# A change to a kernel

A Trainium2 kernel in raw Bass. Each change is traced through the code before it is run; then its result is given, and at the end why.

## The inputs

From the reference program:

~~~python
D_MODEL = 1024
BATCH = 1
SEQ = 1024
DEPTH = 1
DEC_BATCH = 8
DEC_SEQ = 4
PAST_LEN = 4096
PAGE_SIZE = 128
MLA_HEADS = 16
QK_NOPE = 64
QK_ROPE = 32
V_HEAD = 64
Q_LORA = 384
KV_LORA = 256
ROPE_THETA = 10000.0
Q_BLOCK = 128
ATTN_SCALE = (QK_NOPE + QK_ROPE) ** -0.5
SSM_EXPAND = 2
D_INNER = SSM_EXPAND * D_MODEL
SSM_HEADDIM = 64
SSM_HEADS = D_INNER // SSM_HEADDIM
SSM_GROUPS = 4
SSM_STATE = 128
CONV_WIDTH = 4
CONV_DIM = D_INNER + 2 * SSM_GROUPS * SSM_STATE
SSD_CHUNK = 256
D_FF = ((8 * D_MODEL // 3 + 255) // 256) * 256
ALPHA = (2.0 * DEPTH) ** 0.25
BETA = (8.0 * DEPTH) ** -0.25
IN_SPLITS = (Q_LORA, KV_LORA, QK_ROPE, D_INNER, CONV_DIM, SSM_HEADS, 2 * D_MODEL)
IN_OFFSETS = tuple(sum(IN_SPLITS[:i + 1]) for i in range(len(IN_SPLITS) - 1))
D_IN_PROJ = sum(IN_SPLITS)
kernel_name = "hybrid_mla_ssd_gated_deepnorm_step"
~~~

The reference program's inputs, by name, type and shape:

~~~text
x_prompt: float32 [1, 1024, 1024]
x_sample: float32 [8, 4, 1024]
cache_ckv: float32 [1, 320, 128, 256]
cache_kpe: float32 [1, 320, 128, 32]
state_ssm: float32 [1, 8, 32, 64, 128]
state_conv: float32 [1, 8, 3, 3072]
page_table: int32 [8, 32]
w_in: float32 [1, 1024, 7872]
b_gate: float32 [1, 2048]
q_norm_g: float32 [1, 384]
kv_norm_g: float32 [1, 256]
w_uq: float32 [1, 384, 1536]
w_ukv: float32 [1, 256, 2048]
conv_w: float32 [1, 4, 3072]
conv_b: float32 [1, 3072]
dt_bias: float32 [1, 32]
a_log: float32 [1, 32]
d_skip: float32 [1, 32]
ssm_norm_g: float32 [1, 2048]
w_branch_a: float32 [1, 1024, 1024]
w_branch_b: float32 [1, 2048, 1024]
w_out: float32 [1, 1024, 1024]
ln1_g: float32 [1, 1024]
ln1_b: float32 [1, 1024]
w_ffn_gate: float32 [1, 1024, 2816]
w_ffn_up: float32 [1, 1024, 2816]
w_ffn_down: float32 [1, 2816, 1024]
ln2_g: float32 [1, 1024]
ln2_b: float32 [1, 1024]
~~~

## The kernel

This version passes the check below. Parts that the changes do not touch are left out, as marked.

~~~python
from contextlib import ExitStack, contextmanager
import math
import numpy as np
import concourse.bass as bass
from concourse import mybir
F32 = mybir.dt.float32
F32R = mybir.dt.float32r
BF16 = mybir.dt.bfloat16
I32 = mybir.dt.int32
ALU = mybir.AluOpType
ACT = mybir.ActivationFunctionType
AX = mybir.AxisListType.X
P = 128
# ... lines 14 to 22 left out
DI, SH, SP_, SG, SN = 2048, 32, 64, 4, 128
CONV, CW = DI + 2 * SG * SN, 4
# ... lines 25 to 37 left out
        self.sem, self.n, self.loops = sem, 0, []
# ... lines 39 to 43 left out
    def adds(self, by):
        self.n += by
        return by
    def next(self, by=1):
        self.n += by
        return self.value()
# ... lines 50 to 72 left out
LEAD = 6
UNITS = {1: 6, 2: 18, 3: 74, 4: 74, 5: 74, 6: 74}
TOTAL_UNITS = 74 + 6 * 4 + 8 + 6 * (FF // 256)
def constants():
# ... lines 77 to 82 left out
    c = {"ident": np.eye(P), "ones": np.ones((P, P))}
# ... lines 84 to 91 left out
    c["after"] = np.where(at[None, :] <= at[:, None], 0.0, -1e30)
# ... lines 93 to 103 left out
    names = ["ident", "ones", "causal", "causal_s", "same_s", "after", "spread", "eighth", "batch", "newkeys", "fold"]
# ... lines 105 to 114 left out
def build(nc, a, o, stop=99, debug=None):
    sems = {}
    taken = {"yt_full0": ("x_full0", 48), "yt_full1": ("x_full1", 32), "gt_full0": ("st_full", 48),
# ... lines 118 to 133 left out
             "qk_hi": ("qn_hi", 3), "qk_lo": ("relu_ready", 36), "inv_done": ("cb_read", 36), "squares_added": ("bf_ready", 2), "tile_read": ("bt_read", 36), "uk_turned": ("norm_rooted", 2), "uk_ready": ("norm_inverted", 2), "lat_ready": ("norm_row", 6),
             "qlat_ready": ("norm_read", 6), "tok_ready": ("prod_ready", 32)}
    def sem(name):
        if name in taken:
            return sem(taken[name][0])
        if name not in sems:
            sems[name] = nc.alloc_semaphore(name)
        return sems[name]
# ... lines 142 to 153 left out
        if debug is not None and name in debug:
# ... lines 155 to 180 left out
    def const(name):
        at, n = where[name]
        return cst[:, at:at + n]
    ident, ones = const("ident"), const("ones")
    V_GATE, V_QN, V_KVN, V_SSM, V_L1G, V_L1B, V_L2G, V_L2B, V_END = 0, 16, 19, 21, 37, 45, 53, 61, 69
    ps = nc.alloc_psum_tensor("ps", [P, 8, 512], F32)
# ... lines 187 to 199 left out
    d_v = scratch("d_v", [HEADS, P, SEQ // P * VH])
    d_kr = scratch("d_kr", [ROPE, TOK])
    d_kvs = scratch("d_kvs", [KL, NS])
    d_small = scratch("d_small", [SH, TOK])
    d_y = scratch("d_y", [DI, TOK])
    d_att = scratch("d_att", [HEADS * VH, TOK])
    d_acum = scratch("d_acum", [SH, TOK])
    d_x = scratch("d_x", [D_MODEL, TOK])
    w_in = a["w_in"][0]
    w_uq, w_ukv = a["w_uq"][0], a["w_ukv"][0]
    w_a, w_b, w_o = a["w_branch_a"][0], a["w_branch_b"][0], a["w_out"][0]
    w_g, w_u, w_d = a["w_ffn_gate"][0], a["w_ffn_up"][0], a["w_ffn_down"][0]
    ar = Arena(floor)
    xst = [ar(f"xst{b}", [P, D_MODEL]) for b in range(4)]
    rows = ar("rows", [V_END, P])
    drow = ar("drow", [DI // P, 2])
    drow2 = ar("drow2", [DI // P, P])
    ar = Arena(floor)
    small = ar("small", [P, TOK])
    cq = ar("cq", [P, 3, TOK])
    ckv = ar("ckv", [P, 2, TOK])
    qn_hi, qn_lo = ar("qn_hi", [P, 3, TOK], F32R), ar("qn_lo", [P, 3, TOK], F32R)
    kn_hi, kn_lo = ar("kn_hi", [P, 2, TOK], F32R), ar("kn_lo", [P, 2, TOK], F32R)
    rope_t = ar("rope_t", [P, 2, TOK])
    sq = ar("sq", [P, 2, TOK])
    rs = ar("rs", [P, 2, TOK])
    tokst = [sq[:, b, 0:KL + ROPE] for b in range(2)]
    qh = [cq[:, 0], cq[:, 1]]
    kvh = [ckv[:, b, 0:SEQ] for b in range(2)]
    rot, qr = rs[:, 1], [rs[:, 0], ar("qr1", [P, TOK])]
    nstat, ninv = ar("nstat", [P, TOK // TS]), ar("ninv", [P, TOK // TS])
    vst = [t.rearrange("p a n -> p (a n)")[:, 0:4 * 512].rearrange("p (h a n) -> p h a n", h=4, n=VH) for t in (cq[:, 0:2], sq[:, :])]
    R2 = P
    SET_USES = 15
    VBANK = (2, 6, 5, 7)
    R0, R1 = NOPE, QH
    low = floor - 2 * 64 * (-(-KT * TOK * 4 // 64))
    HG = SH // SG
    at_conv = floor + 6 * 64 * (-(-TOK * 4 // 64))
    NCONV = CONV // P
    ar = Arena(floor)
    dt_, acs, dte, cdb = (ar(n, [P, 9, SH]) for n in ("dt_", "acs", "dte", "cdb"))
    cdp = ar("cdp", [P, DI // P, NB])
    at_z = ar.at
    dtr = ar("dtr", [SH, TOK])
    act_ = ar("act_", [SH, TOK])
    hb = ar("hb", [P, 2, SH])
    da, sp_u, sp_z, sp_w, sp_p = (ar(n, [P, 9, SH]) for n in ("da", "sp_u", "sp_z", "sp_w", "sp_p"))
    assert ar.at <= at_conv
    ar = Arena(at_conv)
    at_st = ar.at
    st = ar("st", [CW + 1 + NB * (CW - 1), CONV])
    at_cw = ar.at
    cw = ar("cw", [P, NCONV, CW + 1 + NB * (CW - 1)])
    xraw = [ar(f"xraw{b}", [P, CW - 1 + TOK]) for b in range(2)]
    xs7 = [ar(f"xs7{b}", [P, NB, CW - 1 + NT]) for b in range(2)]
    at_cv = ar.at
    cv = [ar(f"cv{b}", [P, TOK]) for b in range(2)]
    at_so = ar.at
    so = [ar(f"so{b}", [P, TOK]) for b in range(2)]
    at_ccol = ar.at
    ccol = ar("ccol", [P, NCONV, (NB + 1) * (CW - 1)])
    at_crow = ar.at
    crow = ar("crow", [(NB + 1) * (CW - 1), CONV])
    at_xo = ar.at
    xo = ar("xo", [P, 4, TOK])
    SETS, NEWS = 3, 4
    s_x, s_b, s_c, s_a = {}, {}, {}, {}
    def load_set(l, n):
        s_x[l], s_b[l], s_c[l] = ar(f"s_x{l}", [P, 4, n]), ar(f"s_b{l}", [P, n]), ar(f"s_c{l}", [P, n])
        s_a[l] = ar(f"s_a{l}", [P, HG, n])
    ar = Arena(at_z)
    zo = [ar(f"zo{b}", [P, TOK]) for b in range(2)]
    load_set(0, P)
# ... lines 274 to 279 stand in the diff
    s_e[0], s_g[0] = ar("s_e0", [P, HG, P]), ar("s_g0", [P, HG, P])
    s_xd[0], s_xe[0] = ar("s_xd0", [P, HG, SP_]), ar("s_xe0", [P, HG, SP_])
    assert ar.at <= at_cw
    ar = Arena(at_cw)
    s_g[1], s_xd[1] = ar("s_g1", [P, HG, P]), ar("s_xd1", [P, HG, SP_])
    s_y[0], s_y[1] = ar("s_y0", [P, 4, P]), ar("s_y1", [P, 4, P])
    assert ar.at <= at_cv
    ar = Arena(at_cv)
    s_e[1] = ar("s_e1", [P, HG, P])
    s_u = [ar(f"s_u{b}", [2 * NS, 2 * P]) for b in range(2)]
    UPD = ((0, 2, 0), (NS, 6, 0), (0, 2, P), (NS, 6, P))
    assert ar.at <= at_so
    ar = Arena(at_so)
    s_new = [ar(f"s_new{b}", [P, 4, P]) for b in range(NEWS)]
    assert ar.at <= at_ccol
    ar = Arena(at_ccol)
    s_xe[1] = ar("s_xe1", [P, HG, SP_])
    assert ar.at <= at_crow
    ar = Arena(at_crow)
    s_in = [ar(f"s_in{b}", [P, 4, P]) for b in range(NEWS)]
    s_it = ar("s_it", [P, 4, P])
    stout = ar("stout", [P, 4, P])
    assert ar.at <= at_xo
    ar = Arena(at_xo)
    load_set(1, P)
    load_set(2, P)
    state = ar("state", [P, HG, SP_])
    ar = Arena(low)
    QG = NB * HEADS
    HT = HEADS * NT
    kvb = [ar("kvb0", [P, NPG, KL]), None]
    kpb = [ar("kpb0", [P, NPG, ROPE]), None]
    at_wkv = ar.at
    wkv = ar("wkv", [P, 2, HEADS * P])
    at_kvt = ar.at
    kvt = ar("kvt", [P, 2, NPG, P])
    kpt = ar("kpt", [P, NPG // 4, P])
    qall = ar("qall", [P, NB, 3, HT])
    kns = ar("kns", [P, 2, NS])
    krs = ar("krs", [P, NS])
    kts = ar("kts", [P, KL])
    pgi, pgf = ar("pgi", [P, NB], I32), ar("pgf", [P, 2, NB])
    pgx = ar("pgx", [P, 2, NB], mybir.dt.uint32)
    qcur = [ar(f"qcur{b}", [P, 6, HT]) for b in range(2)]
    mx5, rowsum5 = ar("mx5", [P, 5]), ar("rowsum5", [P, 5])
    mrow, nrow, nshift, nmax, total, ri_ = (ar(n, [P, 1]) for n in ("mrow", "nrow", "nshift", "nmax", "total", "ri_"))
    snew = ar("snew", [HT, NS])
    at_g = ar.at
    kvb[1], kpb[1] = ar("kvb1", [P, NPG, KL]), ar("kpb1", [P, NPG, ROPE])
    NBK = NPG // 2
    prb = ar("prb", [P, NBK + 1, P])
    at_prt = ar.at + 704
    ar = Arena(at_prt)
    prt = ar("prt", [P, NBK + 1, P])
    oseq = ar("oseq", [P, NB, KL])
    ar = Arena(at_kvt)
    olat = ar("olat", [P, 2, HEADS, NS])
    oats = ar("oats", [P, HEADS // 2, NS])
    qb, kb, vb = [], [], []
    ar = Arena(low)
    for pp in range(2):
        qk = ar if pp else Arena(base)
        qb.append([qk(f"qb{pp}{h}", [QH, SEQ]) for h in range(2)])
        kb.append([qk(f"kb{pp}{h}", [QH, SEQ]) for h in range(2)])
        if pp == 1:
            at_split = ar.at
# ... lines 346 to 352 stand in the diff
    qs = ar("qs", [NOPE, HEADS, NS])
    qps = ar("qps", [ROPE, HEADS, NS])
    assert ar.at <= at_kvt + 2 * NPG * P * 4
    ar = Arena(at_g)
    pr = [[ar(f"pr{G}{i}", [P, (4 * G + 4 - i // 2) * P]) for i in range(8)] for G in range(2)]
    ptb = [[ar(f"ptb{slot}{h}", [P, 512]) for h in range(2)] for slot in range(2)]
    att = ar("att", [P, SEQ])
    rowmax, negmax, rowsum, rowinv = (ar(n, [P, 16]) for n in ("rowmax", "negmax", "rowsum", "rowinv"))
    NQ = SEQ // P
    qkh, qkl = [], []
    for pp, homes in enumerate(((at_whi, at_ukt), (at_split, ar.at))):
        ars = [Arena(at) for at in homes]
        qkh.append([[ars[h](f"{t}h{pp}{h}", [QH, SEQ], F32R) for t in "qk"] for h in range(2)])
        qkl.append([[ars[h](f"{t}l{pp}{h}", [QH, SEQ], F32R) for t in "qk"] for h in range(2)])
    ar = Arena(low)
    yt = [ar(f"yt{b}", [P, TOK]) for b in range(2)]
    gt = [ar(f"gt{b}", [P, TOK]) for b in range(2)]
    yz = ar("yz", [P, 4, TOK])
    assert ar.at <= at_wkv
    ahi, alo = ar("ahi", [P, KT, TOK], F32R), ar("alo", [P, KT, TOK], F32R)
    mm = ar("mm", [P, KT, TOK])
    assert ar.at >= at_g
    assert ar.at + 3 * TOK * 4 <= at_prt
    srow, sq2, murow, rsrow = ar("srow", [P, TOK]), ar("sq2", [P, 2, TOK]), ar("murow", [P, TOK]), ar("rsrow", [P, TOK])
    stat, inv = ar("stat", [P, TOK // TS]), ar("inv", [P, TOK // TS])
    at_part = ar.at
    part, gnorm = ar("part", [P, TOK]), [rsrow, ar("gnorm1", [P, TOK])]
    ar = Arena(low)
    fhi, flo = ar("fhi", [P, 4, TOK], F32R), ar("flo", [P, 4, TOK], F32R)
    ar = Arena(at_part)
    gain, offset = ar("gain", [P, D_MODEL]), ar("offset", [P, D_MODEL])
    moments, halves = ar("moments", [P, 9, 2]), ar("halves", [P, 9, 2, 6])
    deviation, factor = ar("deviation", [P, 9]), ar("factor", [P, 9])
    sq4 = [sq2[:, 0], sq2[:, 1], srow[:, :], murow[:, :]]
    fg = [sq2[:, 0], sq2[:, 1]]
    ff = [srow, rsrow]
    ytok = [Arena(low + 34048 + b * 4096)(f"ytok{b}", [P, D_MODEL]) for b in range(9)]
# ... lines 390 to 396 stand in the diff
        return bank, f"third_free{min(bank, 2)}"
    def step_of(g, c):
        return 9 * g + c, (9 * g + c) % 2, (8 * g + c) % SETS if c < 8 else SETS, P if c < 8 else NS
    block = nc.Block()
    o_ckv = [o["ckv_prompt"][0, 0], o["ckv_sample"][0].rearrange("b t c -> (b t) c")]
    o_kpe = [o["kpe_prompt"][0, 0], o["kpe_sample"][0].rearrange("b t c -> (b t) c")]
    ctx = ExitStack()
    ctx.enter_context(block)
    @block.sync
    def _(sp):
        k = Counts()
        for name, by in credit.items():
            sp.sem_inc(sem(name), by)
        first = where["ones"][0] + where["ones"][1]
        sp.dma_start(cst[:, 0:first], a["table"][:, 0:first]).then_inc(sem("ident_full"), 16)
        unit = [0]
        def weights(pieces):
            s = unit[0] % RAW
            if unit[0] >= RAW:
                sp.wait_ge(sem("unit_split"), k["unit_split"].next())
            for view, src in pieces:
                sp.dma_start(view(raw[:, s]), src).then_inc(sem(f"raw_full{s}"), k[f"raw_full{s}"].adds(16))
            unit[0] += 1
        def columns(n):
            return lambda r: r.rearrange("p (k n) -> p k n", n=n)
        def tile_of(w, col, n=P):
            return w[:, bass.ds(col, n)].rearrange("(k p) n -> p k n", p=P)
        def x_tile(t):
            src = a["x_prompt"][0, t * P:(t + 1) * P, :] if t < 8 else a["x_sample"].rearrange("b t d -> (b t) d")
            sp.dma_start(xst[t % 4][0:src.shape[0], :], src).then_inc(sem(f"x_full{t % 4}"), k[f"x_full{t % 4}"].adds(16))
        weights([(columns(P), tile_of(w_in, C_KV))])
        for t in range(3):
            x_tile(t)
        weights([(columns(P), tile_of(w_in, C_KV + P))])
        x_tile(3)
        for name, at, n in (("b_gate", V_GATE, 16), ("q_norm_g", V_QN, 3), ("kv_norm_g", V_KVN, 2),
                            ("ssm_norm_g", V_SSM, 16), ("ln1_g", V_L1G, 8), ("ln1_b", V_L1B, 8),
                            ("ln2_g", V_L2G, 8), ("ln2_b", V_L2B, 8)):
            sp.dma_start(rows[at:at + n, :], a[name][0].rearrange("(n p) -> n p", p=P)).then_inc(sem("rows_full"), 16)
        sp.dma_start(drow[:, :], a["d_skip"][0].rearrange("(n p) -> n p", p=2)).then_inc(sem("rows_full"), 16)
        for t in range(4, 9):
            sp.wait_ge(sem("x_turned"), k["x_turned"].next())
            x_tile(t)
        def small_unit():
            def part(j):
                return lambda r: r.rearrange("p (k n) -> p k n", n=P)[:, :, 32 * j:32 * j + 32]
            weights([(part(0), tile_of(w_in, C_DT, 32)), (part(1), tile_of(w_in, C_DT, 32)),
                     (part(2), tile_of(w_in, C_PE, 32))] +
                    [(lambda r, h=h: part(3)(r)[:, :, 16 * h:16 * h + 16], tile_of(w_in, C_PE + 16 * (1 - h), 16)) for h in range(2)])
        for j in range(3):
            weights([(columns(P), tile_of(w_in, C_Q + j * P))])
        small_unit()
        sp.dma_start(cst[:, first:], a["table"][:, first:]).then_inc(sem("cst_full"), 16)
        for j, (r0, r1) in enumerate(((0, R1), (R0, R2))):
            sp.dma_start(rope_t[r0:r1, j, :], a["rope"][j, r0:r1, :]).then_inc(sem("rope_full"), k["rope_full"].adds(16))
        with looped(sp, 2, {k["unit_split"]: 4} | {k[f"raw_full{s}"]: 16 for s in range(RAW)}) as i:
            for j in range(4):
                weights([(lambda r: r[:, 0:3 * 2 * QH].rearrange("p (k n) -> p k n", k=3),
                          tile_of(w_uq, (i * 4 + j) * 2 * QH, 2 * QH))])
        unit[0] += 4
        for j in range(4):
            weights([(columns(512), tile_of(w_ukv, j * 512, 512))])
        if stop < 3:
            return
        sp.wait_ge(sem("unit_done"), 14)
        sp.dma_start(st[0:CW, :], a["conv_w"][0]).then_inc(sem("st_full"), 16)
        sp.dma_start(st[CW:CW + 1, :], a["conv_b"]).then_inc(sem("st_full"), 16)
        sp.dma_start(st[CW + 1:, :], a["state_conv"][0].rearrange("b t c -> (b t) c")).then_inc(sem("st_full"), 16)
        def unit_of(n):
            if n < NCONV:
                weights([(columns(P), tile_of(w_in, C_XBC + (n + DI // P) % NCONV * P))])
            else:
                weights([(columns(P), tile_of(w_in, (C_Z if n < NCONV + 16 else C_G - DI) + (n - NCONV) * P))])
        for n in range(6):
# ... lines 471 to 480 left out
        def step(g, c):
# ... lines 482 to 488 left out
            for dst, src in ((s_x[l][:, :, 0:n], d_xbc[bass.ds(g * 512, 512), at].rearrange("(j p) n -> p j n", p=P)),
                             (s_b[l][:, 0:n], d_xbc[bass.ds(g * P + DI, P), at]),
                             (s_c[l][:, 0:n], d_xbc[bass.ds(g * P + DI + SG * SN, P), at]),
                             (s_a[l][:, :, 0:n], d_acum[bass.ds(g * HG, HG), at].partition_broadcast(P))):
                sp.dma_start(dst, src).then_inc(sem(f"step_full{l}"), k[f"step_full{l}"].adds(16))
        def old_state(g, q):
            if 8 * g + q >= NEWS:
                sp.wait_ge(sem("new_out"), 8 * g + q - NEWS + 1)
# ... lines 497 to 515 left out
        for i in range(LEAD):
# ... lines 517 to 519 left out
        for g in range(SG):
            for c in range(8):
# ... lines 522 to 527 left out
                elif g < SG - 1:
# ... lines 529 to 576 left out
                sp.wait_ge(sem("s_ready"), k["s_ready"].next(16))
# ... lines 578 to 596 left out
        sp.wait_ge(sem("s_ready"), k["s_ready"].next(16))
# ... lines 598 to 645 left out
    def _(pool):
# ... lines 647 to 718 left out
        for i in range(LEAD):
# ... lines 720 to 722 left out
        for g in range(SG):
# ... lines 724 to 727 left out
            for q in range(8):
                if third_with(g, q):
                    third()
                if q == 5 and g < SG - 1:
# ... lines 732 to 764 left out
        pool.wait_ge(sem("s_ready"), HEADS * NQ)
# ... lines 766 to 777 left out
    def _(pe):
# ... lines 779 to 785 left out
        def turn_x(t):
# ... lines 787 to 789 left out
            for j in range(KT):
                last = pe.transpose(x_banks(t)[:, j], xst[t % 4][0:n, j * P:(j + 1) * P], ident[0:n, 0:n])
# ... lines 792 to 816 left out
        pe.transpose(ps[:, 6, 0:V_END], rows[:, :], ident[0:V_END, 0:V_END])
        pe.wait_ge(sem("drow_wide"), 1)
        pe.transpose(ps[:, 6, 128:144], drow2[:, :], ident[0:16, 0:16]).then_inc(sem("vecs_turned"), 1)
# ... lines 820 to 856 left out
        def norm_rows(c):
# ... lines 858 to 861 left out
            for t in range(CH // TS):
                at = c * (CH // TS) + t
                last = pe.matmul(ps[:, 7 - c % 2, t * TS:(t + 1) * TS], ninv[0:TS, at:at + 1].broadcast_to([TS, P]), ident[0:TS, 0:TS],
# ... lines 865 to 881 left out
        def key_tile(i):
# ... lines 883 to 889 left out
            for j in range(2):
                pe.transpose(ps[0:n, 6 + i % 2, j * P:(j + 1) * P], ckv[:, j, i * P:i * P + n], ident[:, :])
            last = pe.transpose(ps[0:n, 6 + i % 2, KL:KL + ROPE], small[R0:R1, i * P:i * P + n], ident[R0:R1, R0:R1])
# ... lines 893 to 926 left out
        for v in range(2):
            for j in range(NCONV // 2):
                n = CW + 1 + NB * (CW - 1)
                last = pe.transpose(ps[:, 6 + v, j * n:(j + 1) * n], st[:, (v * 12 + j) * P:(v * 12 + j + 1) * P],
                                    ident[0:n, 0:n])
# ... lines 932 to 938 left out
        for i in range(9):
            n = P if i < 8 else NS
            last = pe.transpose(ps[0:n, 6, i * SH:(i + 1) * SH], dtr[:, i * P:i * P + n], ident[0:SH, 0:SH])
# ... lines 942 to 945 left out
        pe.matmul(ps[:, 7, 0:256], const("causal"), flat(da), start=True, stop=True)
        pe.matmul(ps[0:NS, 7, 256:288], const("causal_s")[0:NS], da[0:NS, 8], start=True, stop=True)
        pe.matmul(ps[:, 6, 0:256], ones, flat(da), start=True, stop=True)
        last = pe.matmul(ps[0:NS, 6, 256:288], const("same_s")[0:NS], da[0:NS, 8], start=True, stop=True)
# ... lines 950 to 952 left out
        for i in range(8):
            last = pe.matmul(ps[0:SH, 7 - i // 4, i % 4 * P:(i % 4 + 1) * P], da[:, i, :], const("causal"), start=True, stop=True)
# ... lines 955 to 957 left out
        last = pe.matmul(ps[0:SH, 7, 0:NS], da[0:NS, 8, :], const("causal_s")[0:NS], start=True, stop=True)
# ... lines 959 to 961 left out
        spread = const("spread")
# ... lines 963 to 971 left out
        def third():
# ... lines 973 to 978 left out
            if t >= LEAD - 1:
# ... lines 980 to 989 left out
        def ssm_pre(g, c):
# ... lines 991 to 998 left out
            for j in range(4):
                pe.transpose(ps[0:n, XT, j * P:(j + 1) * P], s_x[l][:, j, 0:n], ident)
            pe.transpose(ps[0:n, BC, 0:P], s_b[l][:, 0:n], ident)
            pe.matmul(ps[0:n, BC, P:P + n], s_b[l][:, 0:n], s_c[l][:, 0:n], start=True, stop=True).then_inc(sem("pre_ready"), k["pre_ready"].adds(1))
        def ssm_main(g, c):
# ... lines 1004 to 1007 left out
            elif g:
                pe.wait_ge(sem("new_out"), k["new_out"].next())
# ... lines 1010 to 1022 left out
        def old_state(q):
            pe.wait_ge(sem(f"si_full{q % NEWS}"), k[f"si_full{q % NEWS}"].next(16))
            for j in range(4):
                last = pe.transpose(ps[:, IT, j * P:(j + 1) * P], s_in[q % NEWS][:, j], ident)
            last.then_inc(sem("it_turned"), k["it_turned"].adds(1))
        def ssm_samples(g):
            _, b, _, _ = step_of(g, 8)
            pe.wait_ge(sem("state_ready"), k["state_ready"].next())
            for j in range(4):
                last = pe.transpose(ps[:, PR, j * P:(j + 1) * P], state[:, 2 * j:2 * j + 2].rearrange("p h q -> p (h q)"), ident)
# ... lines 1033 to 1042 left out
            for q in range(NB):
# ... lines 1044 to 1055 left out
                if q:
                    pe.wait_ge(sem("new_out"), k["new_out"].next())
# ... lines 1058 to 1063 left out
                if q == 5 and g < SG - 1:
                    ssm_pre(g + 1, 0)
        def turn_conv_rows(i):
# ... lines 1067 to 1071 left out
            for j in range(4):
                last = pe.transpose(ps[0:(NB + 1) * (CW - 1), 6 + i % 2, j * P:(j + 1) * P], ccol[:, i * 4 + j, :], ident)
            last.then_inc(sem("crow_turned"), k["crow_turned"].adds(1))
        for i in range(LEAD):
            if i == 3:
                ssm_pre(0, 0)
            elif i == LEAD - 1:
# ... lines 1079 to 1084 left out
        for g in range(SG):
# ... lines 1086 to 1095 left out
        pe.wait_ge(sem("xd_ready"), k["xd_ready"].next())
        pe.wait_ge(sem("kr_full"), k["kr_full"].next(96))
        pe.wait_ge(sem("bf_ready"), k["bf_ready"].next(2))
        def scores(pp, G, i, whole=False):
            q, h, b = 4 * G + 3 - i // 2, i % 2, i % 2
            if G == 0 and i == 0 and not whole:
                pe.wait_ge(sem(f"head_full{pp}"), k[f"head_full{pp}"].next(32))
                pe.wait_ge(sem("qk_lo"), k["qk_lo"].next(4))
            first_bank = 2 * b + (i // 2 % 2 if G == 0 else 0)
            pe.wait_ge(sem(f"s_read{b}"), k[f"s_read{b}"].held() - (1 if G == 0 and i >= 2 else 0))
            length = (q + 1) * P
            for c in range(0, length, 512):
                w = min(512, length - c)
                bank = ps[:, first_bank + c // 512, 0:w]
                if whole:
                    pe.matmul(bank, qb[pp][h][:, q * P:(q + 1) * P], kb[pp][h][:, c:c + w], start=True, stop=True)
                else:
                    (qh_, kh), (ql, kl) = qkh[pp][h], qkl[pp][h]
                    for part, (x, y) in enumerate(((qh_, kh), (qh_, kl), (ql, kh))):
                        pe.matmul(bank, x[:, q * P:(q + 1) * P], y[:, c:c + w], start=part == 0, stop=part == 2)
            at = q * P
            last = pe.matmul(ps[:, first_bank + at // 512, at % 512:at % 512 + P], ident_b[:, :], after_b[:, :], start=False, stop=True,
                             skip_group_check=True)
            last.then_inc(sem("s_ready"), k["s_ready"].adds(1))
        def turn_probs(G, kb_):
            c0 = max(kb_ - 4 * G, 0)
            if kb_ >= 4 * G:
                pe.wait_ge(sem("n_ready"), k["n_ready"].next(2))
            for h in range(2):
                pe.wait_ge(sem(f"pt_read{h}"), k[f"pt_read{h}"].held())
                for c in range(c0, 4):
                    last = pe.transpose(ps[:, 4 + h, c * P:(c + 1) * P], pr[G][2 * (3 - c) + h][:, kb_ * P:(kb_ + 1) * P], ident)
                last.then_inc(sem(f"t_ready{h}"), k[f"t_ready{h}"].adds(1))
        def weigh(pp, G, kb_):
            c0 = max(kb_ - 4 * G, 0)
            first = kb_ == 4 * G + 3
            if first:
                pe.wait_ge(sem(f"o_read{G}"), k[f"o_read{G}"].held())
            for h in range(2):
                last = pe.matmul(ps[64 * h:64 * h + 64, 6 + G, c0 * P:512], vb[pp][h][:, kb_, :], ptb[kb_ % 2][h][:, c0 * P:512],
                                 start=first, stop=kb_ == 0, skip_group_check=True)
            if kb_ == 0:
                last.then_inc(sem("o_ready"), k["o_ready"].adds(1))
        def later_rows(pp, final=False):
            for i in range(8):
                scores(pp, 1, i, final)
                if i % 2 == 0:
                    turn_probs(0, 3 - i // 2)
                    if i:
                        weigh(pp, 0, 4 - i // 2)
                    elif not final:
                        weigh(1 - pp, 1, 0)
        def earlier_rows(pp, more=True):
            for i in range(8):
                if more:
                    scores(1 - pp, 0, i)
                turn_probs(1, 7 - i)
                if not more and stop >= 6:
                    turn_key_weights(i)
                if i:
                    weigh(pp, 1, 8 - i)
                else:
                    weigh(pp, 0, 0)
        def turn_key_weights(i):
            if i == 0:
                pe.wait_ge(sem("late_full"), k["late_full"].next(96))
                for b in range(2):
                    pe.wait_ge(sem(f"s_read{b}"), k[f"s_read{b}"].same())
            if i >= 4:
                pe.wait_ge(sem("uk_ready"), k["uk_ready"].next())
            for h in range(2 * i, 2 * i + 2):
                for j in range(2):
                    last = pe.transpose(ps[0:NOPE, i % 4, (h % 2 * 2 + j) * P:(h % 2 * 2 + j + 1) * P], wkv[:, j, h * P:h * P + NOPE], ident)
            last.then_inc(sem("uk_turned"), k["uk_turned"].adds(1))
        per_two = {k["s_ready"]: 32, k["n_ready"]: 32, k["o_ready"]: 4} | {k["qk_lo"]: 8} | pairs(k, {"head_full": 32, "s_read": 16, "pt_read": 24,
                   "t_ready": 24, "o_read": 2})
        for i in range(8):
            scores(0, 0, i, True)
        pe.wait_ge(sem("head_full0"), k["head_full0"].next(32))
        pe.wait_ge(sem("bt_read"), k["bt_read"].next())
        pe.wait_ge(sem("cb_read"), k["cb_read"].next())
        pe.wait_ge(sem("y_out"), k["y_out"].next())
        pe.wait_ge(sem("new_out"), k["new_out"].next())
        later_rows(0, True)
        with looped(pe, HEADS // 4 - 1, per_two):
            earlier_rows(0)
            later_rows(1)
            earlier_rows(1)
            later_rows(0)
        earlier_rows(0)
        later_rows(1)
        earlier_rows(1, False)
        for h in range(2):
            pe.wait_ge(sem(f"pt_read{h}"), k[f"pt_read{h}"].same())
        weigh(1, 1, 0)
        if stop < 6:
            return
        pe.wait_ge(sem("uk_ready"), k["uk_ready"].next(4))
        for j in range(2):
            for h in range(HEADS):
                last = pe.matmul(ps[:, j, h * NS:(h + 1) * NS], ukt[:, h, j * P:(j + 1) * P], qs[:, h, :], start=True, stop=True)
        last.then_inc(sem("lat_ready"), k["lat_ready"].adds(1))
        for b in range(2):
            pe.wait_ge(sem(f"pt_read{b}"), k[f"pt_read{b}"].same())
            pe.wait_ge(sem(f"o_read{b}"), k[f"o_read{b}"].same())
        def turn_keys(b, i, first=False):
            if i < 2 or i == 2 + NBK // 2 * 2:
                h = 0 if i == 0 else 1
                if i < 2:
                    pe.wait_ge(sem(f"kv_full{b}{h}"), k[f"kv_full{b}{h}"].next(32))
            if not first or i >= 3:
                pe.wait_ge(sem(f"keys_read{(i + 1) % 2}"), k[f"keys_read{(i + 1) % 2}"].next())
            for r in range(4):
                if i < 2:
                    src = kpb[b][:, 16 * i + 4 * r:16 * i + 4 * r + 4, :].rearrange("p r c -> p (r c)")
                else:
                    g, j = divmod(i - 2, 2)
                    src = kvb[b][:, 8 * r + 4 * (g % 2) + g // 2, j * P:(j + 1) * P]
                last = pe.transpose(ps[:, 4 + i % 3, r * P:(r + 1) * P], src, ident)
            last.then_inc(sem("keys_turned4"), k["keys_turned4"].adds(1))
        def key_scores(b):
            half = lambda c, s: ps[64 * s:64 * s + 64, c, :]
            pe.wait_ge(sem("cur_ready"), k["cur_ready"].next(5))
            for c in range(4):
                pe.wait_ge(sem("keys_read0"), k["keys_read0"].value(5 - 2 * c))
                pe.wait_ge(sem("keys_read1"), k["keys_read1"].value(4 - 2 * c))
                for r in range(4 if c == 0 else 0):
                    for s in range(2):
                        for bank in range(4):
                            rows_ = slice(32 * bank, 32 * bank + 32)
                            pe.matmul(half(bank, s)[:, r * P:(r + 1) * P], qcur[b][rows_, 2 + bank, :], kpt[rows_, 2 * r + s, :],
                                      start=r == 0, stop=False, skip_group_check=True)
                for j in range(2):
                    for s in range(2):
                        g = 2 * c + s
                        last = pe.matmul(half(c, s), qcur[b][:, j, :], kvt[:, j, 4 * g:4 * g + 4, :].rearrange("p r n -> p (r n)"),
                                         start=False, stop=j == 1, skip_group_check=True)
                last.then_inc(sem("scores_ready"), k["scores_ready"].adds(1))
                if c == 0:
                    pe.wait_ge(sem("olat_read"), k["olat_read"].held())
                    for j in range(2):
                        pe.matmul(ps[0:HT, 7, KL:KL + NS], qcur[b][:, j, :], kns[:, j, :], start=j == 0, stop=False)
                    pe.matmul(ps[0:HT, 7, KL:KL + NS], qcur[b][:, 2, :], krs[:, :], start=False, stop=True).then_inc(sem("new_ready"), k["new_ready"].adds(1))
        def turn_weights(c):
            pe.wait_ge(sem("probs_ready"), k["probs_ready"].next())
            blocks = range(4 * c, 4 * c + 4) if c < 4 else (NBK,)
            for i in blocks:
                at = ps[:, c, (i % 4) * P:(i % 4 + 1) * P] if c < 4 else ps[:, 7, 384:512]
                last = pe.transpose(at, prb[:, i, :], ident)
            last.then_inc(sem("weights_turned"), k["weights_turned"].adds(1))
        def values(b, r):
            if r == 0:
                pe.wait_ge(sem("weights_read1"), k["weights_read1"].next(3))
                pe.wait_ge(sem("weights_read0"), k["weights_read0"].next(2))
            for c in range(4):
                for s in range(2):
                    last = pe.matmul(ps[64 * s:64 * s + 64, 7, 0:KL], prt[:, 4 * c + r, 64 * s:64 * s + 64], kvb[b][:, 8 * r + 4 * s + c, :],
                                     start=r == c == 0, stop=r == c == 3 and s == 1)
            if r % 2:
                last.then_inc(sem("kv_used"), k["kv_used"].adds(1))
            if r == 3:
                pe.matmul(ps[0:64, 7, 0:KL], prt[:, NBK, 0:64], kts[:, :], start=False, stop=True)
                pe.matmul(ps[:, 7, KL:KL + 5], const("fold"), rowsum5[:, :], start=True, stop=True,
# ... lines 1259 to 1282 left out
        for q in range(NB):
            for j in range(2):
                last = pe.matmul(ps[:, 2 + j, q * HT:(q + 1) * HT], oseq[:, q, j * P:(j + 1) * P], const("fold")[:, 0:HT], start=True, stop=True)
# ... lines 1286 to 1304 left out
        def group_rows(c0, c1):
            for c in range(c0, c1):
# ... lines 1307 to 1310 left out
                for t in range(CH // TS):
                    at = c * (CH // TS) + t
                    last = pe.matmul(ps[:, 7 - c % 2, t * TS:(t + 1) * TS], inv[0:TS, at:at + 1].broadcast_to([TS, P]), ident[0:TS, 0:TS],
# ... lines 1314 to 1370 left out
        def spread(c):
            pe.wait_ge(sem("inverted"), k["inverted"].next())
            for t in range(CH // TS):
                at = c * (CH // TS) + t
                last = pe.matmul(ps[:, 7, t * TS:(t + 1) * TS], inv[0:TS, at:at + 1].broadcast_to([TS, P]), ident[0:TS, 0:TS], start=True, stop=True)
# ... lines 1376 to 1424 left out
        def sum_onto(i):
            n = P if i < 8 else NS
            at, bank = slice(i * P, i * P + n), (6, 0, 2, 4)[i % 4]
            for e in range(KT):
                last = pe.matmul(ps[0:n, bank + e // 4, e % 4 * P:(e % 4 + 1) * P], mm[:, e, at], ident, start=False, stop=e % 4 == 3)
# ... lines 1430 to 1445 left out
    def _(act):
# ... lines 1447 to 1602 left out
        def ssm_samples(g):
# ... lines 1604 to 1607 left out
            for q in range(NB):
# ... lines 1609 to 1612 left out
                act.wait_ge(sem("new_out"), k["new_out"].next())
                act.dma_start(rows_(o["ssm_sample"][0, q]), s_new[q % NEWS][:, :, :]).then_inc(sem(f"new_stored{q % NEWS}"), k[f"new_stored{q % NEWS}"].adds(16))
                if q == 5 and g < SG - 1:
                    ssm_exps(g + 1, 0)
            y_store(g, 8)
        for i in range(LEAD):
# ... lines 1619 to 1621 left out
        for g in range(SG):
# ... lines 1623 to 1750 left out
        for g in range(4):
# ... lines 1752 to 1761 left out
            act.activation(stat[0:TS, :], ps[0:TS, 6, CH:CH + TOK // TS], ACT.Sqrt, bias=epsc[0:TS, 1:2],
                           scale=1.0 / (DI // SG)).then_inc(sem("rooted"), k["rooted"].adds(1))
# ... lines 1764 to 1842 left out
    def _(dve):
# ... lines 1844 to 2036 left out
        if stop < 4:
            return
        def ssm_prep(g, c):
            _, b, l, n = step_of(g, c)
            wide = lambda t, m: t[0:n, c, g * HG:(g + 1) * HG].unsqueeze(2).broadcast_to([n, HG, m])
            dve.wait_ge(sem(f"step_full{l}"), k[f"step_full{l}"].next(64))
            dve.tensor_tensor(s_g[b][0:n, :, 0:n], s_a[l][0:n, :, 0:n], wide(acs, n), ALU.subtract).then_inc(sem("dm_ready"), k["dm_ready"].adds(1))
            dve.wait_ge(sem("pre_ready"), k["pre_ready"].next())
            xt = ps[0:n, 3, :].rearrange("p (h q) -> p h q", q=SP_)
            dve.tensor_tensor(s_xd[b][0:n], xt, wide(dt_, SP_), ALU.mult).then_inc(sem("xd_ready"), k["xd_ready"].adds(1))
            dve.wait_ge(sem("bt_read"), k["bt_read"].next())
            dve.tensor_tensor(s_cb[b][0:n, 0:n], ps[0:n, 4, P:P + n],
                              (const("causal") if n == P else const("causal_s"))[0:n, :], ALU.mult).then_inc(sem("cb_read"), k["cb_read"].adds(1))
        def ssm_decays(g, c):
            _, b, l, n = step_of(g, c)
            if c:
                dve.wait_ge(sem("e_ready"), k["e_ready"].next())
                dve.tensor_tensor(s_e[b][:, :, 0:n], s_e[b][:, :, 0:n], s_c[l][:, 0:n].unsqueeze(1).broadcast_to([P, HG, n]),
                                  ALU.mult).then_inc(sem("ec_ready"), k["ec_ready"].adds(1))
            dve.wait_ge(sem("cb_read"), k["cb_read"].same())
            dve.wait_ge(sem("exp_ready"), k["exp_ready"].next())
            dve.tensor_tensor(s_g[b][0:n, :, 0:n], s_g[b][0:n, :, 0:n],
                              s_cb[b][0:n, 0:n].unsqueeze(1).broadcast_to([n, HG, n]), ALU.mult).then_inc(sem("g_ready"), k["g_ready"].adds(1))
        def ssm_y(g, c):
            _, b, l, n = step_of(g, c)
            dve.wait_ge(sem(f"y_stored{b}"), k[f"y_stored{b}"].held(16))
            for j in range(4):
                last = dve.scalar_tensor_tensor(out=s_y[b][:, j, 0:n], in0=s_x[l][:, j, 0:n], scalar=dskip[:, g * 4 + j:g * 4 + j + 1],
                                                in1=ps[:, 5, j * n:(j + 1) * n], op0=ALU.mult, op1=ALU.add)
            last.then_inc(sem("y_out"), k["y_out"].adds(1))
        def ssm_state(g, c):
            if c:
                dve.wait_ge(sem("state_read"), k["state_read"].next())
                dve.tensor_tensor(state[:, :, :], state[:, :, :], cdb[:, c, g * HG:(g + 1) * HG].unsqueeze(2).broadcast_to([P, HG, SP_]), ALU.mult).then_inc(step.sem, step.adds(1))
                dve.wait_ge(step.sem, step.same())
            dve.wait_ge(sem("prod_ready"), k["prod_ready"].next())
            prod = ps[:, 6, :].rearrange("p (h q) -> p h q", q=SP_)
            if c:
                dve.tensor_tensor(state[:, :, :], state[:, :, :], prod, ALU.add).then_inc(sem("state_ready"), k["state_ready"].adds(1))
            else:
                dve.tensor_copy(state[:, :, :], prod).then_inc(sem("state_ready"), k["state_ready"].adds(1))
        def sample_rows(g, q):
            _, b, _, _ = step_of(g, 8)
            for r in range(2):
                last = dve.tensor_scalar(s_u[q % 2][NS * r:NS * r + NS, :].rearrange("p (a n) -> p a n", a=2),
                                         s_xe[b][0:NS].rearrange("p (a r h) q -> p r a (h q)", a=2, r=2)[:, r],
                                         const("batch")[0:NS, q:q + 1], None, ALU.mult)
            last.then_inc(sem("u_ready"), k["u_ready"].adds(1))
        def ssm_samples(g):
            dve.wait_ge(sem("end_turned"), k["end_turned"].next())
            if g == 0:
                dve.wait_ge(sem("stored"), 80)
            dve.wait_ge(sem("st_stored"), k["st_stored"].held(16))
            dve.tensor_copy(stout[:, :, :], ps[:, 6, :].rearrange("p (j n) -> p j n", n=P)).then_inc(sem("end_read"), k["end_read"].adds(1))
            dve.wait_ge(sem("xe_ready"), k["xe_ready"].next(9))
            for q in range(2):
                sample_rows(g, q)
            for q in range(NB):
                l = q % NEWS
                dve.wait_ge(sem("upd_ready"), k["upd_ready"].next())
                dve.wait_ge(sem(f"new_stored{l}"), k[f"new_stored{l}"].held(16))
                for j in range(4):
                    last = dve.scalar_tensor_tensor(
                        out=s_new[l][:, j], in0=s_in[l][:, j], in1=ps[:, UPD[j][1], UPD[j][2]:UPD[j][2] + P], op0=ALU.mult, op1=ALU.add,
                        scalar=cdp[:, g * 4 + j, q:q + 1])
                last.then_inc(sem("new_out"), k["new_out"].adds(1))
                if q < NB - 2:
                    sample_rows(g, q + 2)
                if q == 5 and g < SG - 1:
                    ssm_prep(g + 1, 0)
                    ssm_decays(g + 1, 0)
            dve.wait_ge(sem("off_done"), k["off_done"].next(8))
            ssm_y(g, 8)
# ... lines 2110 to 2115 stand in the diff
            conv_rows(i)
        ssm_decays(0, 0)
        for i in range(2, 6):
            conv_rows(i)
        for g in range(SG):
            for c in range(8):
                ssm_prep(g, c + 1)
                ssm_decays(g, c + 1)
                dve.wait_ge(sem("y_ready"), k["y_ready"].next())
                ssm_y(g, c)
                ssm_state(g, c)
            ssm_samples(g)
# ... lines 2128 to 2135 stand in the diff
            dve.wait_ge(sem("pages_full"), k["pages_full"].next(16 * NB))
            dve.tensor_copy(pgf[:, 0], pgi[:, :]).then_inc(step.sem, step.adds(1))
            dve.wait_ge(step.sem, step.same())
            dve.tensor_scalar(pgf[:, 0], pgf[:, 0], 8.0, const("eighth"), ALU.mult, ALU.add).then_inc(step.sem, step.adds(1))
            dve.wait_ge(step.sem, step.same())
            dve.tensor_scalar(pgf[:, 1], pgf[:, 0], 1.0, None, ALU.add).then_inc(step.sem, step.adds(1))
            dve.wait_ge(step.sem, step.same())
            dve.tensor_copy(pgx[:, :, :], pgf[:, :, :]).then_inc(sem("index_ready"), k["index_ready"].adds(1))
        def row_max(G, i):
            n = G * 8 + i
            length = (4 * G + 4 - i // 2) * P
            first_bank = 2 * (i % 2) + (i // 2 % 2 if G == 0 else 0)
            src = ps[:, first_bank:first_bank + 2, :].rearrange("p a n -> p (a n)")[:, 0:length] if G else ps[:, first_bank, 0:length]
            dve.wait_ge(sem("s_ready"), k["s_ready"].next())
            dve.tensor_reduce(negmax[:, n:n + 1], src, AX, ALU.max, negate=True).then_inc(sem("m_ready"), k["m_ready"].adds(1))
        def row_inverse(G, i):
            n = G * 8 + i
            dve.wait_ge(sem(f"s_read{i % 2}"), k[f"s_read{i % 2}"].next())
            dve.reciprocal(rowinv[:, n:n + 1], rowsum[:, n:n + 1]).then_inc(sem("inv_ready"), k["inv_ready"].adds(1))
        def turned(G, kb_):
            c0 = max(kb_ - 4 * G, 0)
            dve.wait_ge(sem("t_ready0"), k["t_ready0"].next())
            dve.tensor_copy(ptb[kb_ % 2][0][:, c0 * P:512], ps[:, 4, c0 * P:512]).then_inc(sem("pt_read0"), k["pt_read0"].adds(1))
        def first_lower_parts(i):
            h, t = divmod(i, 2)
            dve.wait_ge(sem("qk_hi"), k["qk_hi"].next())
            dve.tensor_tensor(qkl[1][h][t][:, :], (qb, kb)[t][1][h][:, :], qkh[1][h][t][:, :].bitcast(F32), ALU.subtract).then_inc(sem("qk_lo"), k["qk_lo"].adds(1))
        def later_rows(first=False):
            for i in range(8):
                row_max(1, i)
                row_inverse(*((1, i - 1) if i else (0, 7)))
                if i % 2 == 0:
                    turned(0, 3 - i // 2)
                if first and i - 1 in FIRST_SPLITS:
                    first_lower_parts(FIRST_SPLITS.index(i - 1))
        def earlier_rows(more=True):
            for i in range(8):
                if more:
                    row_max(0, i)
                if more or i == 0:
                    row_inverse(*((0, i - 1) if i else (1, 7)))
                turned(1, 7 - i)
        for i in range(8):
            row_max(0, i)
            if i:
                row_inverse(0, i - 1)
        later_rows(True)
        page_rows()
        with looped(dve, HEADS // 4 - 1, {k["s_ready"]: 32, k["m_ready"]: 32, k["inv_ready"]: 32, k["t_ready0"]: 24,
                                          k["pt_read0"]: 24} | pairs(k, {"s_read": 16})):
            earlier_rows()
            later_rows()
            earlier_rows()
            later_rows()
        earlier_rows()
        later_rows()
        earlier_rows(False)
        if stop < 6:
            return
        dve.wait_ge(sem("late_full"), k["late_full"].next(96))
        for b in range(2):
            dve.memset(qcur[b][:, 2:6, :], 0.0).then_inc(step.sem, step.adds(1))
        dve.memset(mx5[:, :], -1e30).then_inc(step.sem, step.adds(1))
        dve.memset(rowsum5[:, :], 0.0).then_inc(step.sem, step.adds(1))
        dve.wait_ge(sem("prompt_over"), 1)
        dve.memset(prb[:, NBK, :], 0.0).then_inc(step.sem, step.adds(1))
        dve.wait_ge(step.sem, step.same())
        for r in range(4):
            dve.tensor_copy(qall[32 * r:32 * r + 32, :, 2, :].rearrange("p b (h t) -> p b h t", t=NT),
                            qps[:, :, :].rearrange("p h (b t) -> p b h t", t=NT)).then_inc(step.sem, step.adds(1))
        dve.wait_ge(step.sem, step.same())
        dve.wait_ge(sem("qlat_ready"), k["qlat_ready"].next(2))
        def queries(b, q):
# ... lines 2209 to 2222 left out
        def sequence(b, q, more):
# ... lines 2224 to 2226 left out
            dve.tensor_tensor(snew[:, :], ps[0:HT, 7, KL:KL + NS], const("newkeys")[0:HT, bass.ds(q * NS, NS)], ALU.add).then_inc(step.sem, step.adds(1))
# ... lines 2228 to 2521 left out
~~~

## The check

Each version is built for the chip and then run in the instruction-level simulator with its race detector on. The run must end, and the outputs must be finite and agree with the reference within bounds. A version can fail by a data race, a semaphore race, a deadlock, NaN or inf, wrong values, a read of memory that it has not written, or a refusal by the build. The simulator fills memory that was never written with NaN and refuses most reads of bytes that still belong to an earlier tile. The race detector takes semaphore waits and drains, with what follows from them, as order. Queue order serves between TensorE's matmuls and transposes, except in the row-tile case below; on another engine it does not order a compute instruction's write after an earlier compute instruction's read, whatever the distance. It also counts as data races, when nothing orders them, two engines on one PSUM bank and 32-partition quadrant, reads included; two matmuls from different row tiles of one tiling mode into one bank and quadrant; and two Pool instructions in which different Q7 cores both read or both write the same 16 partitions, the cores being counted from each operand's start partition. A wait on an engine's compute instruction covers its earlier compute instructions. Most reads of SBUF or PSUM bytes last written under another tensor's name are refused, padding included.

## Change 1, to the kernel above

~~~diff
--- before.py
+++ after.py
@@ -274,6 +274,7 @@
     load_set(SETS, NS)
     s_bt = [ar(f"s_bt{b}", [P, P]) for b in range(2)]
     s_cb = [ar(f"s_cb{b}", [P, P]) for b in range(2)]
+    ident_b, after_b = ar("ident_b", [P, P], BF16), ar("after_b", [P, P], BF16)
     assert ar.at <= at_conv
     s_e, s_g, s_xd, s_xe, s_y = {}, {}, {}, {}, {}
     ar = Arena(at_st)
@@ -346,7 +347,6 @@
             assert ar.at + 4 * SEQ * 4 <= at_wkv
             ar = Arena(at_kvt)
         vb.append([ar(f"vb{pp}{h}", [P, SEQ // P, VH]) for h in range(2)])
-    ident_b, after_b = ar("ident_b", [P, P], BF16), ar("after_b", [P, P], BF16)
     assert ar.at <= floor
     at_ukt = ar.at
     ukt = ar("ukt", [NOPE, HEADS, KL])
@@ -390,7 +390,7 @@
     sqb = yz[:, :, :].rearrange("p a n -> p (a n)")[:, 0:KT * CH].rearrange("p (e n) -> p e n", n=CH)
     NF = FF // 256
     def third_with(g, q):
-        return g < SG - 1 or q < 8 - LEAD
+        return g < SG - 1 or q in (4, 7)
     SPLITS, FIRST_SPLITS = (3, 4, 5, 6), (1, 2, 3, 5)
     def bank_of(t):
         bank = (0, 1, 2, 5, 7, 1)[t] if t < LEAD else t % 2
@@ -2110,6 +2110,8 @@
         def conv_rows(i):
             dve.wait_ge(sem("crow_turned"), k["crow_turned"].next())
             dve.tensor_copy(crow[:, i * 512:(i + 1) * 512], ps[0:27, 6 + i % 2, :]).then_inc(sem("crow_ready"), k["crow_ready"].adds(1))
+        dve.tensor_copy(ident_b[:, :], ident).then_inc(sem("bf_ready"), k["bf_ready"].adds(1))
+        dve.tensor_copy(after_b[:, :], const("after")).then_inc(sem("bf_ready"), k["bf_ready"].adds(1))
         dve.wait_ge(sem("prep_read"), k["prep_read"].next(3))
         ssm_prep(0, 0)
         for i in range(2):
@@ -2128,8 +2130,6 @@
         if stop < 5:
             return
         dve.wait_ge(sem("unit_done"), 74)
-        dve.tensor_copy(ident_b[:, :], ident).then_inc(sem("bf_ready"), k["bf_ready"].adds(1))
-        dve.tensor_copy(after_b[:, :], const("after")).then_inc(sem("bf_ready"), k["bf_ready"].adds(1))
         def page_rows():
             dve.memset(krs[:, :], 0.0).then_inc(sem("pads_ready"), k["pads_ready"].adds(1))
             dve.memset(kts[:, :], 0.0).then_inc(sem("pads_ready"), k["pads_ready"].adds(1))
~~~

### Trace

1. Hunks in order.
 - ident_b and after_b (BF16, 256 bytes each) move into the at_z arena after s_cb.
 - Their old place before ukt goes, so at_ukt drops 512 bytes.
 - third_with for g=3 changes from q 0,1 to q 4,7.
 - DVE makes the two copies, each incrementing bf_ready, before the prep_read wait.
 - The same copies after `dve.wait_ge(sem("unit_done"), 74)` go.

2. Does the new place fit? TOK is 1024+32=1056, so one row is 4224 bytes. From floor: the four [9,32] tables 4608, cdp 512, so at_z is 5120. Then zo 8448 → 13568, set 0 7168 → 20736, set 3 1792 → 22528, s_bt 1024 → 23552, s_cb 1024 → 24576, the new pair 512 → 25088. at_conv is 6·4224=25344. The assert holds by 256 bytes.

3. Who shares floor+24576..25088? ckv spans 16896..25344, so kvh[1] lies there earlier. The new writes stand ahead of the prep_read wait, whereas s_cb, also over ckv, is written after it. Which earlier DVE wait covers the readers of kvh[1] is in left-out lines, so this stays open.

4. Is anything laid over the pair while attention reads it? low is floor−67584, so the pair sits at low+92160..92672. kvb0, kpb0, wkv, kvt and kpt end at low+90112; qall runs to 96256 and contains it. The printed qall writes follow `earlier_rows(False)` and the qlat_ready wait, after the scores. vb1 ends at low+57344, where at_ukt now begins; the split home there takes 16384, to 73728, and ukt with qs and qps ends at 77824, below 86016. The layout is clear of the pair after phase 4 starts.

5. Counts: third runs 24 times in g 0..2, and twice for g=3 both before and after, so 74 units stay. bf_ready still reaches 2 and squares_added starts after 2. The matmul operands stay BF16 in SBUF. Neither total nor legality changes.

6. What went with the moved increment? Before, PE's `k["bf_ready"].next(2)` was met only after DVE had finished every ssm_samples and had passed unit_done 74. Now it is met before ssm_prep(0, 0). The remaining printed waits ahead of the scores are xd_ready and kr_full 96. Which DVE reads relied on the lost order?

7. Run g=3, q=7. DVE waits upd_ready, then four scalar_tensor_tensor read `ps[:, UPD[j][1], ...]`: banks 2, 6, 2, 6 on all partitions, the last incrementing new_out to 32. On PE, ssm_main waits new_out once per g from 1, and the sample loop waits for q 1..7. By the end of g=3 that is 3 + 4·7 = 31. The 32nd is the printed `pe.wait_ge(sem("new_out"), k["new_out"].next())`, standing after the first scores loop.

8. That loop is scores(0, 0, i, True) for i 0..7. For i=0 first_bank is 0. For i=1, b=1 and i//2%2=0, so first_bank is 2: a matmul with start=True writes ps[:, 2, 0:512]. The head_full wait is skipped because whole is True. s_read1 held is a hand-over from the score reader, with no printed tie to DVE's samples. So PE can write bank 2 while DVE reads it for q=7. The PSUM page of the Trainium skill says that a TensorE write and a VectorE read on one bank and quadrant at once raise a collision, whatever the address.

9. Could xd_ready close it? Its last increment is the c=8 ssm_prep of g=3, before ssm_samples in DVE's order; it cannot cover q=7. Could kr_full? Its DMAs and the waits in front of them are in left-out lines; a wait there on new_out 32 would close it, and none is printed.

10. Banks 0 and 1: the last two thirds now run at q 4 and 7 into t%2, bank 0 then bank 1. scores i=0 writes bank 0 and i=2 bank 1, and if the evacuation of those thirds reached PE only through bf_ready, that link is gone too. The drains are left out, so this is a second, weaker suspicion of the same sort.

11. Weighing: space, counts and dtypes hold. The early write over kvh[1] is possible only through unseen waits. The bank 2 reuse is the leading fault: PE holds new_out 31, the 32nd wait follows the write, and the order that bf_ready carried has been removed. The forecast is a data race on PSUM bank 2, with a pass only if the kr_full loads carry the missing order.

Verdict before the run: it fails with a data race (chance of passing: 33 in 100).

### Result

The version failed with a data race.

~~~text
PsumBankConflict: PSUM bank conflict (core 0): DVE READ(ps) and the earlier PE WRITE(ps) both use PSUM bank 2, partitions 0-31, and nothing orders them: the earlier instruction is PE instruction #6711 and engine DVE is only synchronized with PE instructions through #6707.
Prior Instruction I-9498 :  PE Matmult out=[dt.float32@ps_set+1408:[[4096, 128], [1, 128]]] in=[dt.bfloat16@after_b_121_set:[[128, 128], [1, 128]], dt.bfloat16@ident_b_120_set:[[128, 128], [1, 128]]] start_tensor_calc=False stop_tensor_calc=True tile_size=(128, 128) tile_position=(0, 0)  update:S[s_ready]++1
Current Instruction I-19645 : DVE TensorScalarPtr wait:S[v_stored1]>=160 out=[dt.float32@s_new3_136_set:[[512, 128], [1, 128]]] in=[dt.float32@s_in3_141_set:[[512, 128], [1, 128]], dt.float32@cdp_84_set+103:[[128, 128], [1, 1]], dt.float32@ps_set+1024:[[4096, 128], [1, 128]]] op0=AluOpType.mult reverse0=False op1=AluOpType.add reverse1=False apply_transpose=False is_tensor_scalar_addr=False is_scalar_tensor_tensor=True is_tensor_tensor_scan=False negate_second_output=False 
~~~

## Trying a fix

Step 8 found this fault: PE's matmul at `ps` 1408 is `scores(0, 0, 1, True)` in bank 2, DVE's read at 1024 with `cdp` 103 is g=3, q=7, j=0. The waits for `new_out` 32 and, for step 10, `unit_done` 74 must precede that loop.

~~~diff
--- before.py
+++ after.py
@@ -1097,4 +1097,6 @@
         pe.wait_ge(sem("kr_full"), k["kr_full"].next(96))
         pe.wait_ge(sem("bf_ready"), k["bf_ready"].next(2))
+        pe.wait_ge(sem("unit_done"), 74)
+        pe.wait_ge(sem("new_out"), k["new_out"].next())
         def scores(pp, G, i, whole=False):
             q, h, b = 4 * G + 3 - i // 2, i % 2, i % 2
@@ -1176,5 +1178,4 @@
         pe.wait_ge(sem("cb_read"), k["cb_read"].next())
         pe.wait_ge(sem("y_out"), k["y_out"].next())
-        pe.wait_ge(sem("new_out"), k["new_out"].next())
         later_rows(0, True)
         with looped(pe, HEADS // 4 - 1, per_two):
~~~

PE reaches bank 2 only after DVE's last sample read, and the count 32 is the old one, merely taken earlier. `unit_done` 74 gives PE directly the `unit_done` count that `bf_ready` used to bring from DVE. No deadlock is expected, since DVE needed neither score first. The remaining risk is the new dates of the last two thirds and the copies over `kvh[1]`, whose other users are left out; passing is likely. Chance of passing: 77 in 100.

The patched version passed the check.

By the code the `new_out` wait alone orders the reported pair, since its 32nd increment sits on DVE's last read for g=3, q=7. The run does not separate the two waits, because the patch adds both. "must precede that loop" asks too much: `new_out` need only precede i=1, the first bank 2 write, so for this fault i=0 need not wait for it. The `unit_done` wait guesses at left-out drains of banks 0 and 1, where no run reported a fault. Together the two waits give back nearly all of the order that the old `bf_ready` wait carried: of DVE's work ahead of the old copies, only `ssm_y(3, 8)` need no longer precede the first score.

## Why change 1 failed

The PSUM page of the Trainium skill states the rule: TensorE writing and VectorE reading one bank and quadrant at once raises a collision with wrong data. Before the change, DVE's copies followed all `ssm_samples`, so the `bf_ready` wait covered its PSUM reads. The unordered write could also replace the update before DVE reads it, so a chip is exposed too, though the timing was not run there.

The trace in hindsight. Steps 7 and 8 decided it, and their arithmetic holds: 3+28=31 waits, and bank 2 at i=1. The sums of steps 2 and 5, 25088 of 25344 bytes and 24+2 calls, hold as well.

One clause of step 4 is false: the printed `qall` copies stand before the `qlat_ready` wait, after the `late_full` and `prompt_over` waits. They still come after the scores, since DVE's earlier `row_max` calls wait on `s_ready`, so the step's conclusion does not change.

Steps 3, 9 and 10 rested on left-out lines, and step 7 on the unseen condition before `elif g:`. The failing run settles step 9: kr_full did not carry the order.

Step 10's suspicion on banks 0 and 1 was not reported. The kvh[1] doubt of step 3 did not fail in the simulator, where the patched version keeps the early copies.

To carry over. When a semaphore increment moves earlier on an engine, list the earlier accesses its old position covered for the waiter, and check that some other order puts them before the waiter's first conflicting access to the same SBUF bytes or the same PSUM bank and quadrant.
